# A change to a kernel

A Trainium2 kernel in Tile. Each change is traced through the code before it is run; then its result is given, and at the end why.

## The inputs

From the reference program:

~~~python
D_MODEL = 1024
BATCH = 1
SEQ = 1024
DEPTH = 2
N_MEM = 256
X_HEADS = 4
X_HEAD_DIM = 128
X_WIDTH = X_HEADS * X_HEAD_DIM
MLA_HEADS = 12
QK_NOPE = 128
QK_ROPE = 64
V_HEAD = 128
Q_LORA = 384
KV_LORA = 256
ROPE_THETA = 10000.0
MIX_WIDTH = MLA_HEADS * V_HEAD
INNER = MIX_WIDTH + X_WIDTH
RWKV_HEAD = 64
RWKV_HEADS = MIX_WIDTH // RWKV_HEAD
DECAY_LORA = 64
ICLR_LORA = 64
GN_EPS = 64e-5
NORM_EPS = 1e-6
Q_BLOCK = 128
N_MIXERS = 2
N_MLA = (DEPTH + 1) // 2
N_RWKV = DEPTH // 2
MLA_IN = Q_LORA + KV_LORA + QK_ROPE + X_WIDTH + INNER
RWKV_SHIFT = 3 * MIX_WIDTH + DECAY_LORA + ICLR_LORA
RWKV_IN = RWKV_SHIFT + X_WIDTH + INNER
kernel_name = 'hybrid_mla_rwkv7_memxattn_gated'
_first_inputs = setup_inputs
_narrow_inputs = setup_inputs
~~~

The reference program's inputs, by name, type and shape:

~~~text
x: float32 [1, 1024, 1024]
mem: float32 [1, 256, 1024]
positions: int32 [1, 1024]
norm_g: float32 [2, 1024]
mem_norm_g: float32 [2, 1024]
w_mem_kv: float32 [2, 1024, 1024]
w_in_mla: float32 [1, 1024, 3264]
mla_q_norm_g: float32 [1, 384]
mla_kv_norm_g: float32 [1, 256]
mla_w_uq: float32 [1, 384, 2304]
mla_w_ukv: float32 [1, 256, 3072]
w_in_rwkv: float32 [1, 1024, 7296]
rwkv_mu: float32 [1, 4736]
rwkv_w0: float32 [1, 1536]
rwkv_w2: float32 [1, 64, 1536]
rwkv_a0: float32 [1, 1536]
rwkv_a2: float32 [1, 64, 1536]
rwkv_k_k: float32 [1, 1536]
rwkv_k_a: float32 [1, 1536]
rwkv_r_k: float32 [1, 1536]
rwkv_gn_w: float32 [1, 1536]
rwkv_gn_b: float32 [1, 1536]
w_out: float32 [2, 2048, 1024]
final_g: float32 [1024]
~~~

## The kernel

This version passes the check below. Parts that the changes do not touch are left out, as marked.

~~~python
from contextlib import ExitStack
import numpy as np
import concourse.bass as bass
from concourse import mybir
F32 = mybir.dt.float32
F32R = mybir.dt.float32r
BF16 = mybir.dt.bfloat16
I32 = mybir.dt.int32
AF = mybir.ActivationFunctionType
ALU = mybir.AluOpType
AX = mybir.AxisListType
PSUM = bass.MemoryType.PSUM
DRAM = bass.MemoryType.DRAM
P = 128
T = 512
S = 1024
D = 1024
NH = 12
C0 = float(np.exp(-0.5))
S0 = (10, 10, 0)
B0 = 12
MH = (13, 14, 15, 16)
EG = 1
F0 = ((20, 4), (21, 4), (22, 4), (23, 8), (24, 13))
F1 = ((25, 12), (26, 16))
ATT_SCALE = float(192.0 ** -0.5)
MEM_SCALE = float(128.0 ** -0.5)
NEG = -1.0e30
TWO_PI = 6.283185307179586
HALF_PI = 1.5707963267948966
RC1 = 6.28125
RC2 = float(np.float32(round((TWO_PI - RC1) * 2.0**21) / 2.0**21))
RC3 = float(np.float32(TWO_PI - RC1 - RC2))
CCOL, CONES, CI, CB, CAM, CU = 0, 8, 136, 264, 392, 648
NCST = CU + 256
PNG, PMG, PFG, PQG, PKVG, PMU, PW0 = 0, 16, 32, 40, 43, 45, 82
PA0, PKK, PKA, PRK, PGW, PGB = PW0 + 12, PW0 + 24, PW0 + 36, PW0 + 48, PW0 + 60, PW0 + 72
NPRM = PW0 + 84
def interleave(*gens):
    live = [[0, n, g] for g, n in gens]
    while live:
        it = min(live, key=lambda x: (x[0] + 1) / x[1])
        it[0] += 1
        if next(it[2], "end") == "end":
            live.remove(it)
class Build:
    def __init__(self, tc, A, st):
        self.tc, self.nc, self.A = tc, tc.nc, A
        self.n = 0
        pool = lambda name, bufs, **kw: st.enter_context(tc.tile_pool(name=name, bufs=bufs, **kw))
        self.const = pool("const", 1)
        self.wp = pool("w", 4)
        self.w2p = pool("w2", 1)
        self.ws = pool("ws", 4)
        self.smp = pool("sm", 4)
        self.heap = pool("heap", 54)
        self.heap2 = pool("heap2", 12)
        self.mmp = pool("mmp", 2, space=PSUM)
        self.dram = pool("dram", 1, space=DRAM)
        self.ysp = [None, None]
        dt = lambda s: self.dram.tile([P, T], F32, tag=s, name=s)
        self.mkd = [[dt(f"mk{l}{i}") for i in range(2)] for l in range(2)]
        self.mvd = [[dt(f"mv{l}{i}") for i in range(2)] for l in range(2)]
        self.carry = [self.dram.tile([P, P], F32, tag=f"cr{p}", name=f"cr{p}") for p in range(NH)]
        self.setup()
    def name(self, s):
        self.n += 1
        return f"{s}_{self.n}"
    def g(self, shape=(P, T), dt=F32, s="g"):
        return self.heap.tile(list(shape), dt, tag="g", name=self.name(s))
    def e(self, s, dt=F32):
        return self.heap2.tile([P, T], dt, tag="e", name=self.name(s))
    def c(self, shape, dt, s):
        return self.const.tile(list(shape), dt, tag=s, name=s)
# ... lines 75 to 90 left out
    def pc(self, i):
        return self.prm[:, i : i + 1]
    def split(self, hi, lo, src):
        self.nc.scalar.copy(hi, src)
        self.nc.vector.tensor_sub(lo, src, hi.bitcast(F32))
    def split_scaled(self, src, scale, s):
        hi, lo = self.g(dt=F32R, s=s + "h"), self.g(dt=F32R, s=s + "l")
        self.nc.scalar.activation(hi[:], src, AF.Copy, scale=scale)
        self.nc.vector.scalar_tensor_tensor(lo[:], src, scale, hi[:].bitcast(F32), ALU.mult, ALU.subtract)
        return hi, lo
    def split_g(self, src, s):
        hi, lo = self.g(dt=F32R, s=s + "h"), self.g(dt=F32R, s=s + "l")
        self.split(hi[:], lo[:], src)
        return hi, lo
    def weights(self, src, cols=1024):
        nc = self.nc
        res = []
        for c in range(0, cols, T):
            n = min(T, cols - c)
            raw = self.wp.tile([P, T], F32, tag="wr", name=self.name("wr"))
            hi = self.ws.tile([P, T], F32R, tag="wh", name=self.name("wh"))
            lo = self.ws.tile([P, T], F32R, tag="wl", name=self.name("wl"))
            nc.sync.dma_start(raw[:, :n], src[:, c : c + n])
            nc.scalar.copy(hi[:, :n], raw[:, :n])
            nc.gpsimd.tensor_sub(lo[:, :n], raw[:, :n], hi[:, :n].bitcast(F32))
            res.append((hi, lo))
        return res
    def mm3(self, ps, a, b, start, stop):
        mm = self.nc.tensor.matmul
        mm(ps, a[0], b[0], start=start, stop=False)
        mm(ps, a[0], b[1], start=False, stop=False)
        mm(ps, a[1], b[0], start=False, stop=stop)
    def mmt(self):
        return self.mmp.tile([P, T], F32, tag="mm", name=self.name("mm"))
    def gemm(self, ps, w, x, K, cw=128):
        per = T // cw
        for k in range(K):
            hi, lo = w[k // per]
            o = (k % per) * cw
            self.mm3(ps, (hi[:, o : o + cw], lo[:, o : o + cw]), x[k], k == 0, k == K - 1)
    def squares(self, acc, x, N=T):
        nc = self.nc
        if acc is None:
            acc = self.g(s="sqa")
            nc.scalar.activation(acc[:, :N], x, AF.Square)
        else:
            sq = self.g(s="sqb")
            nc.scalar.activation(sq[:, :N], x, AF.Square)
            nc.vector.tensor_add(acc[:, :N], acc[:, :N], sq[:, :N])
        return acc
    def rstd(self, acc, width, aux, N=T):
        nc = self.nc
        ps = aux()
        nc.tensor.matmul(ps[:, :N], self.ones, acc[:, :N], start=True, stop=True)
        std = self.g(s="std")
        nc.scalar.activation(std[:, :N], ps[:, :N], AF.Sqrt, bias=self.eps_n, scale=1.0 / width)
        r = self.g(s="rstd")
        nc.vector.reciprocal(r[:, :N], std[:, :N])
        return r
    def normed(self, x, gcol, r, N=T):
        t = self.g(s="nrm")
        self.nc.vector.scalar_tensor_tensor(t[:, :N], x, self.pc(gcol), r[:, :N], ALU.mult, ALU.mult)
        return t
    def mem_norm(self, l, aux):
        nc, A = self.nc, self.A
        raw = []
        for i in range(4):
            t = self.g(s="memr")
            nc.sync.dma_start(t[:], A["memT"][:, i * T : (i + 1) * T])
            raw.append(t)
        half = lambda k: raw[k // 2][:, (k % 2) * 256 : (k % 2) * 256 + 256]
        acc = None
        for k in range(8):
            acc = self.squares(acc, half(k), 256)
        r = self.rstd(acc, D, aux, 256)
        ms = []
        for i in range(4):
            t = self.g(s="mn")
            for j in range(2):
                k = 2 * i + j
                nc.vector.scalar_tensor_tensor(
                    t[:, j * 256 : j * 256 + 256], half(k), self.pc(PMG + l * 8 + k), r[:, :256], ALU.mult, ALU.mult
                )
            hi, lo = self.split_g(t[:], "m")
            for j in range(2):
                ms.append((hi[:, j * 256 : j * 256 + 256], lo[:, j * 256 : j * 256 + 256]))
        return ms
    def mem_kv(self, l, ms):
        nc, A = self.nc, self.A
        mk, mv = [], []
        for h in range(4):
            if h % 2 == 0:
                mk.append(self.g([P, 2, 256], s="mk"))
            w = self.weights(A["wmk"][l, h])
            ps = self.mmt()
            self.gemm(ps[:, :256], w, ms, 8)
            nc.scalar.copy(mk[-1][:, h % 2, :], ps[:, :256])
        for cb in range(2):
            ws = self.weights(A["wmv"][l, cb, 0]) + self.weights(A["wmv"][l, cb, 1])
            ps = self.mmt()
            for mb in range(2):
                for k in range(8):
                    hi, lo = ws[k // 2]
                    o = (k % 2) * 256
                    m = tuple(x[:, mb * P : mb * P + P] for x in ms[k])
                    self.mm3(
                        ps[:, mb * 256 : mb * 256 + 256], m, (hi[:, o : o + 256], lo[:, o : o + 256]), k == 0, k == 7
                    )
            t = self.g(s="mv")
            nc.scalar.copy(t[:], ps[:])
            mv.append(t)
        for i, t in enumerate(mk):
            nc.sync.dma_start(self.mkd[l][i][:].rearrange("p (h m) -> p h m", h=2), t[:])
        for i, t in enumerate(mv):
            nc.sync.dma_start(self.mvd[l][i][:], t[:])
    def softmax(self, segs, out=None):
        nc = self.nc
        sm = self.smp.tile([P, 8], F32, tag="sm", name=self.name("sm"))
        n = len(segs)
        for i, (ps, own, _) in enumerate(segs):
            nc.vector.tensor_reduce(sm[:, i : i + 1], ps[:, :own], AX.X, ALU.max, negate=True)
# ... lines 212 to 221 left out
        for p, (ps, own, _) in zip(out, segs):
            nc.vector.tensor_scalar_mul(p[:, :own], p[:, :own], sm[:, 4:5])
        return out
    def mem_attn(self, l, h, q, s_tile, pt_tile, o_tile):
        nc = self.nc
        raw = self.g(s="mkr")
        nc.sync.dma_start(raw[:, :256], self.mkd[l][h // 2][:, h % 2 * 256 : h % 2 * 256 + 256])
        src = self.mvd[l][h // 2][:].rearrange("p (b c) -> p b c", b=2)[:, :, h % 2 * P : h % 2 * P + P]
        nc.sync.dma_start(raw[:, 256:].rearrange("p (b c) -> p b c", b=2), src)
        k = self.g(dt=F32R, s="mks")
        self.split(k[:, :256], k[:, 256:], raw[:, :256])
        k = (k[:, :256], k[:, 256:])
        v = self.g([P, 2, 2, P], F32R, s="mvs")
        self.split(v[:, 0], v[:, 1], raw[:, 256:].rearrange("p (b c) -> p b c", b=2))
        pr = []
        for j in range(4):
# ... lines 238 to 244 left out
        for mb in range(2):
            pt = pt_tile()
            for j in range(4):
                nc.tensor.transpose(pt[:, j * P : j * P + P], pr[j][:, mb * P : mb * P + P], self.ident)
            hl = self.split_g(pt[:], "mpt")
            self.mm3(ps_o[:], (v[:, 0, mb, :], v[:, 1, mb, :]), (hl[0][:], hl[1][:]), mb == 0, mb == 1)
        return ps_o
    def out_proj(self, l, hf, xin, fin, ring, tile, groups=((12, 16), (0, 4), (4, 8), (8, 12)), direct=None):
        nc, A = self.nc, self.A
        xs, acc = [], None
        for k0, k1 in groups:
            raw, ys = [], []
            for k in range(k0, k1):
                t = direct(k) if direct else None
                if t is None:
                    t = self.g(s="yr")
                    nc.sync.dma_start(t[:], self.ysp[l][k][hf][:])
                raw.append(t)
            for t in raw:
                hi, lo = ring(s="yh", dt=F32R), ring(s="yl", dt=F32R)
                self.split(hi[:], lo[:], t[:])
                ys.append((hi[:], lo[:]))
            n = (k1 - k0) * P
            for m in range(8):
                if k0 == groups[0][0]:
                    xs.append(self.g(s="xr"))
                    nc.sync.dma_start(xs[m][:], xin(m, hf))
                o = m % 2 * T + k0 % 4 * P
                ws = self.weights(A["wo"][l, k0 // 4, m // 2][:, o : o + n], n)
                ps = tile()
                self.gemm(ps[:], ws, ys, k1 - k0)
                nc.vector.tensor_add(xs[m][:], ps[:], xs[m][:])
                if k0 == groups[-1][0]:
                    acc = self.squares(acc, xs[m][:])
                    fin(m, xs[m], acc)
                yield
    def norm_split(self, xs, acc, gcol, aux, second=0):
        nc = self.nc
        r = self.rstd(acc, D, aux)
        for k, x in enumerate(xs):
            nc.vector.scalar_tensor_tensor(x[:], x[:], self.pc(gcol + k), r[:], ALU.mult, ALU.mult)
            hi, lo = ((self.e if k < second else self.g)(s=s, dt=F32R) for s in ("xnh", "xnl"))
            self.split(hi[:], lo[:], x[:])
            yield hi[:], lo[:]
    def layer0(self):
        nc, A, tc = self.nc, self.A, self.tc
        with ExitStack() as st:
            pool = lambda name, bufs, **kw: st.enter_context(tc.tile_pool(name=name, bufs=bufs, **kw))
            lp = pool("l0", 1)
            psb = pool("l0b", 3, space=PSUM)
            pst = pool("l0t", 2, space=PSUM)
            pso = pool("l0o", 1, space=PSUM)
            b_tile = lambda: psb.tile([P, T], F32, tag="b", name=self.name("b"))
            t_tile = lambda: pst.tile([P, T], F32, tag="pt", name=self.name("pt"))
            o_tile = lambda: pso.tile([P, T], F32, tag="po", name=self.name("po"))
            tl = lambda shape, dt, s: lp.tile(list(shape), dt, tag=s, name=s)
            xn, rx = [], []
            def load_x(hf):
                raws = [self.g(s="x") for _ in range(8)]
                for k, t in enumerate(raws):
                    nc.sync.dma_start(t[:], A["xT"][k * P : k * P + P, hf * T : hf * T + T])
                yield
                acc, xs = None, []
                xn.append(xs)
                for k, t in enumerate(raws):
                    hi, lo, g = self.g(dt=F32R, s="xh"), self.g(dt=F32R, s="xl"), self.pc(PNG + k)
                    nc.scalar.activation(hi[:], t[:], AF.Copy, scale=g)
                    nc.vector.scalar_tensor_tensor(lo[:], t[:], g, hi[:].bitcast(F32), ALU.mult, ALU.subtract)
                    acc = self.squares(acc, t[:])
                    xs.append((hi[:], lo[:]))
                    if k == 7:
                        rx.append(self.rstd(acc, D, b_tile))
                    yield
            def proj(i, hfs=(0, 1)):
                w = self.weights(A["wu0"][i])
                res = []
                for hf in hfs:
                    ps = self.mmt()
                    self.gemm(ps[:], w, xn[hf], 8)
                    t = self.e("u")
                    nc.vector.tensor_mul(t[:], ps[:], rx[hf][:])
                    res.append(t)
                return res
            raw = [[None] * 6 for _ in range(2)]
            def low(hf):
                for i in range(6):
                    w = self.weights(A["wu0"][i])
                    ps = self.mmt()
                    self.gemm(ps[:], w, xn[hf], 8)
                    t = raw[hf][i] = self.e("c")
                    nc.scalar.copy(t[:], ps[:])
                    nc.vector.tensor_mul(t[:], t[:], rx[hf][:])
                    yield
            def lora(i0, n, gcol, hf, alloc):
                acc = None
                for t in raw[hf][i0 : i0 + n]:
                    acc = self.squares(acc, t[:])
                r = self.rstd(acc, n * P, b_tile)
                res = []
                for i, t in enumerate(raw[hf][i0 : i0 + n]):
                    nc.vector.scalar_tensor_tensor(t[:], t[:], self.pc(gcol + i), r[:], ALU.mult, ALU.mult)
                    hi, lo = (alloc(f"c{x}{i0 + i}{hf}") for x in "hl")
                    self.split(hi[:], lo[:], t[:])
                    res.append((hi[:], lo[:]))
                return res
            cos, sin = tl([P, S], F32, "cos"), tl([P, S], F32, "sin")
            def tables(hf):
                pi = self.heap.tile([P, T], I32, tag="g", name=self.name("pos"))
                nc.sync.dma_start(pi[:], A["pos"][:, hf * T : hf * T + T].broadcast_to([P, T]))
                ang, n = self.g(s="ang"), self.g(s="rn")
                nc.vector.tensor_copy(ang[:], pi[:])
                nc.vector.tensor_scalar_mul(ang[:], ang[:], self.col(0))
                nc.vector.tensor_scalar_mul(n[:], ang[:], 1.0 / TWO_PI)
                ni = self.heap.tile([P, T], I32, tag="g", name=self.name("ni"))
                nc.vector.tensor_copy(ni[:], n[:])
                nc.vector.tensor_copy(n[:], ni[:])
                for rc in (RC1, RC2, RC3):
                    nc.vector.scalar_tensor_tensor(ang[:], n[:], -rc, ang[:], ALU.mult, ALU.add)
                for sg in (1.0, -1.0):
                    nc.vector.tensor_scalar(n[:], ang[:], sg, TWO_PI / 2, ALU.mult, ALU.is_gt)
                    nc.vector.scalar_tensor_tensor(ang[:], n[:], -sg * TWO_PI, ang[:], ALU.mult, ALU.add)
                nc.vector.tensor_scalar(ang[:], ang[:], 3.1415925, -3.1415925, ALU.min, ALU.max)
                sl = slice(hf * T, hf * T + T)
                nc.scalar.activation(sin[:, sl], ang[:], AF.Sin)
                nc.vector.tensor_scalar_mul(sin[:, sl], sin[:, sl], self.col(4))
                nc.vector.scalar_tensor_tensor(n[:], ang[:], -1.0, ang[:], ALU.mult, ALU.max)
                nc.scalar.activation(cos[:, sl], n[:], AF.Sin, bias=self.col(3), scale=-1.0)
            def rope(q, hf):
                sl = slice(hf * T, hf * T + T)
                sw, t = self.g(s="rs"), self.g(s="rt")
                for b in range(4):
                    nc.sync.dma_start(sw[32 * b : 32 * b + 32, :], q[32 * (b ^ 1) : 32 * (b ^ 1) + 32, :])
                nc.vector.tensor_mul(t[:], q[:], cos[:, sl])
                nc.gpsimd.tensor_mul(sw[:], sw[:], sin[:, sl])
                nc.vector.tensor_add(t[:], t[:], sw[:])
                return t
            idb, msk = tl([P, P], BF16, "idb"), tl([P, P], BF16, "msk")
            self.ysp[0] = [[self.dram.tile([P, T], F32, tag=f"y0_{k}_{hf}", name=f"y0_{k}_{hf}") for hf in range(2)] for k in range(16)]
            gsp = [[self.dram.tile([P, T], F32, tag=f"g0_{k}_{hf}", name=f"g0_{k}_{hf}") for hf in range(2)] for k in range(16)]
            cq, ckv, kr = [], [], []
            def lows(hf):
                cq.append(lora(0, 3, PQG, hf, lambda s: tl([P, T], F32R, s)))
                yield
                ckv.append(lora(3, 2, PKVG, hf, lambda s: self.g(dt=F32R, s=s)))
                yield
                kr.append(self.split_g(rope(raw[hf][5], hf)[:], "kr"))
                yield
            for _ in load_x(0):
                pass
            later = load_x(1)
            next(later)
            steps = low(0)
            next(steps)
            next(steps)
            nc.sync.dma_start(self.cst[:, CI:], A["cst"][:, CI:])
            nc.vector.tensor_copy(idb[:], self.ident)
            nc.gpsimd.memset(msk[:], 0.0)
            nc.gpsimd.affine_select(
                out=msk[:], in_=msk[:], pattern=[[-1, P]], compare_op=ALU.is_ge, fill=NEG, base=0, channel_multiplier=1
            )
            interleave((later, 8), (steps, 4))
            def gate(m):
                res = proj(10 + m)
                for t in res:
                    nc.scalar.activation(t[:], t[:], AF.Silu)
                return res
            def mem_heads():
                for h in range(4):
                    qs = [self.split_scaled(t[:], MEM_SCALE, "qm") for t in proj(6 + h)]
                    yield
                    gates = gate(12 + h)
                    yield
                    for hf in range(2):
                        q = (qs[hf][0][:], qs[hf][1][:])
                        po = self.mem_attn(0, h, q, b_tile, t_tile, o_tile)
                        y = self.g(s="y")
                        nc.vector.tensor_mul(y[:], po[:], gates[hf][:])
                        nc.sync.dma_start(self.ysp[0][12 + h][hf][:], y[:])
                        yield
            def gates():
                for m in range(12):
                    for hf, t in enumerate(gate(m)):
                        nc.sync.dma_start(gsp[m][hf][:], t[:])
                    yield
            tables(0)
            steps = low(1)
            interleave((steps, 3), (lows(0), 3))
            ms, early = [], gates()
            def memory():
                ms.extend(self.mem_norm(0, b_tile))
                yield
                tables(1)
                yield
            interleave((steps, 3), (memory(), 2))
            for _ in range(2):
                next(early)
            self.mem_kv(0, ms)
            interleave((mem_heads(), 16), (early, 10), (lows(1), 9))
            heads = [dict() for _ in range(NH)]
            def project(h):
                hp, hd = h // 2, heads[h]
                rot = []
                if h % 2 == 0:
                    w = self.weights(A["wuq"][12 + hp], 384)
                    hd["qr"], heads[h + 1]["qr"] = [], []
                    for hf in range(2):
                        ps = self.mmt()
                        self.gemm(ps[:], w, cq[hf], 3)
                        q = self.g(s="rq")
                        nc.scalar.activation(q[:], ps[:], AF.Copy, scale=ATT_SCALE)
                        rot.append(rope(q, hf))
                        yield
                hd["qn"], hd["kn"] = [], []
                w = self.weights(A["wuq"][h], 384)
                for hf in range(2):
                    ps = self.mmt()
                    self.gemm(ps[:], w, cq[hf], 3)
                    hd["qn"].append(self.split_scaled(ps[:], ATT_SCALE, "qn"))
                    yield
                w = self.weights(A["wkn"][h], 256)
                for hf in range(2):
                    ps = self.mmt()
                    self.gemm(ps[:], w, ckv[hf], 2)
                    hd["kn"].append(self.split_g(ps[:], "kn"))
                    yield
                for t in rot:
                    a, b = self.g(dt=F32R, s="qsa"), self.g(dt=F32R, s="qsb")
                    nc.scalar.copy(a[0:64, :], t[0:64, :])
                    nc.scalar.copy(b[64:128, :], t[64:128, :])
                    nc.vector.tensor_sub(a[64:128, :], t[0:64, :], a[0:64, :].bitcast(F32))
                    nc.vector.tensor_sub(b[0:64, :], t[64:128, :], b[64:128, :].bitcast(F32))
                    hd["qr"].append(a)
                    heads[h + 1]["qr"].append(b)
                if h % 2 == 0:
                    w = self.weights(A["wv"][hp], 512)[0]
                    hd["v"] = heads[h + 1]["v"] = []
                    for tb in range(4):
                        ps = self.mmt()
                        for j in range(2):
                            t0 = (tb % 2 * 2 + j) * P
                            for k in range(2):
                                c = ckv[tb // 2][k]
                                self.mm3(
                                    ps[:, j * 256 : j * 256 + 256],
                                    (c[0][:, t0 : t0 + P], c[1][:, t0 : t0 + P]),
                                    (w[0][:, k * 256 : k * 256 + 256], w[1][:, k * 256 : k * 256 + 256]),
                                    k == 0,
                                    k == 1,
                                )
                        hd["v"].append(self.split_g(ps[:], "v"))
                        yield
            def scores(h, gq):
# ... lines 497 to 500 left out
                for j in range(2):
# ... lines 502 to 506 left out
                    for kh in range((nk + T - 1) // T):
# ... lines 508 to 510 left out
                        kn = hd["kn"][kh]
                        ps = b_tile()
                        o = ps[:, :n]
                        mm(o, qh, kn[0][:, :n], start=True, stop=False)
                        mm(o, qh, kn[1][:, :n], start=False, stop=False)
                        mm(o, ql, kn[0][:, :n], start=False, stop=False)
                        mm(o, qs, kr[kh][0][:, :n], start=False, stop=False)
                        last = k0 + full == nk
                        mm(o, qs, kr[kh][1][:, :n], start=False, stop=not last)
                        if last:
                            mm(ps[:, own - k0 - P : own - k0], idb[:], msk[:], start=False, stop=True)
                        segs.append((ps, min(T, own - k0), full))
                    res.append(self.softmax(segs, [self.e("p") for _ in segs]))
                return res
            def values(h, gq, pr):
                hd = heads[h]
# ... lines 527 to 531 left out
                for kb2 in range(nk // 256):
                    pt = t_tile()
                    for i in range(2):
                        for j in range(2):
                            o, kb = i * 256 + j * P, kb2 * 2 + i
                            src = pr[j][kb // 4][:, kb % 4 * P : kb % 4 * P + P]
                            nc.tensor.transpose(pt[:, o : o + P], src, self.ident)
                    hl = self.split_g(pt[:], "pt")
                    for i in range(2):
                        kb = kb2 * 2 + i
# ... lines 542 to 554 left out
            def attend():
                tasks = [(h, gq) for h in range(NH) for gq in range(4)]
                ahead = 2
                prs = [scores(*t) for t in tasks[:ahead]]
                for i, t in enumerate(tasks):
                    if i + ahead < len(tasks):
                        prs.append(scores(*tasks[i + ahead]))
                    yield
                    values(*t, prs[i])
                    yield
            for _ in project(0):
                pass
            for _ in project(1):
                pass
            att = attend()
            for h in range(NH):
                nxt = project(h + 2) if h + 2 < NH else iter(())
                for i in range(8):
                    next(att)
                    next(nxt, None)
                for _ in nxt:
                    pass
    def layer1(self, x1, first, second):
        nc, A, tc = self.nc, self.A, self.tc
        with ExitStack() as st:
            pool = lambda name, bufs, **kw: st.enter_context(tc.tile_pool(name=name, bufs=bufs, **kw))
# ... lines 581 to 587 left out
            a_tile = lambda: psa.tile([P, T], F32, tag="a", name=self.name("a"))
            b_tile = lambda: psb.tile([P, T], F32, tag="b", name=self.name("b"))
            c_tile = lambda: psc.tile([P, T], F32, tag="c", name=self.name("c"))
            y_tile = lambda: psy.tile([P, T], F32, tag="y", name=self.name("y"))
            x_tile = lambda: psx.tile([P, T], F32, tag="x", name=self.name("mm"))
            tl = lambda shape, dt, s: lp.tile(list(shape), dt, tag=s, name=s)
            rmask = tl([P, T], BF16, "rmask")
            nc.gpsimd.memset(rmask[:], 1.0)
            nc.gpsimd.memset(rmask[:].rearrange("p (c t) -> p c t", t=64)[:, :, 0:1], 0.0)
            prev = tl([P, 37], F32, "prev")
            nc.vector.memset(prev[:], 0.0)
            ARs = [tl([P, 8, 256], F32, f"AR{i}") for i in range(3)]
            XTs = [tl([P, 8, 64], F32, f"XT{i}") for i in range(2)]
            U2 = tl([P, 4, P], F32, "U2")
            for t in ARs + XTs + [U2]:
                nc.gpsimd.memset(t[:], 0.0)
            self.ysp[1] = [[self.dram.tile([P, T], F32, tag=f"y1_{k}_{hf}", name=f"y1_{k}_{hf}") for hf in range(2)] for k in range(16)]
            am = self.cst[:, CAM : CAM + 256]
            env = dict(rmask=rmask, am=am, ip=ip, a_tile=a_tile, b_tile=b_tile, c_tile=c_tile, y_tile=y_tile)
            xns, twa = [None, None], [tl([P, T], F32R, f"twa{i}") for i in range(2)]
            items = [dict(AR=ARs[i % 3], XT=XTs[i % 2], U2=U2, p=i % NH, hf=i // NH, twa=twa) for i in range(2 * NH)]
            def proj(i, hf, tile=self.mmt):
                w = self.weights(A["wu1"][i])
                ps = tile()
                self.gemm(ps[:], w, xns[hf], 8)
                return ps
            def shifted(i, hf):
                ps = proj(i, hf)
                t = self.g(s="u")
                nc.scalar.activation(t[:], ps[:], AF.Copy, scale=self.omu[:, i : i + 1])
                mu = self.pc(PMU + i)
                nc.vector.scalar_tensor_tensor(t[:, 1:], ps[:, : T - 1], mu, t[:, 1:], ALU.mult, ALU.add)
                pv = prev[:, i : i + 1]
                nc.vector.scalar_tensor_tensor(t[:, 0:1], pv, mu, t[:, 0:1], ALU.mult, ALU.add)
                if hf == 0:
                    nc.vector.tensor_copy(pv, ps[:, T - 1 :])
                return t
            def begin(hf):
                def load(k):
                    t = self.g(s="x1")
                    nc.sync.dma_start(t[:], x1(k, 1))
                    return t
                xs = first[0][0] if hf == 0 else map(load, range(8))
                xns[hf] = []
                for x in self.norm_split(xs, first[hf][1], PNG + 8, a_tile, 6 * hf):
                    xns[hf].append(x)
                    yield
            def low_rank(hf):
                wa, (tw, ta) = shifted(36, hf), twa
                nc.scalar.activation(wa[0:64, :], wa[0:64, :], AF.Tanh)
                nc.scalar.copy(tw[0:64, :], wa[0:64, :])
                nc.scalar.copy(ta[64:128, :], wa[64:128, :])
                nc.vector.tensor_sub(tw[64:128, :], wa[0:64, :], tw[0:64, :].bitcast(F32))
                nc.vector.tensor_sub(ta[0:64, :], wa[64:128, :], ta[64:128, :].bitcast(F32))
            def gate(m, hf, tile=self.mmt):
                ps = proj(41 + m, hf, tile)
                sg = self.g(s="sg")
                nc.scalar.activation(sg[:], ps[:], AF.Silu)
                return sg
            def gated(m, hf, mix, sg):
                nc.vector.tensor_mul(sg[:], mix, sg[:])
                nc.sync.dma_start(self.ysp[1][m][hf][:], sg[:])
            def project(i):
                d = items[i]
                for j, n in enumerate("rkv"):
                    d[n] = shifted(12 * j + d["p"], d["hf"])
                    yield
            def early_gates(*its):
                for i in its:
                    items[i]["sg"] = gate(items[i]["p"], items[i]["hf"])
                    yield
            def scan(i):
                d = items[i]
                if "sg" not in d:
                    d["sg"] = gate(d["p"], d["hf"])
                    yield
                yield from self.scan(d, env)
                nc.sync.dma_start(self.ysp[1][d["p"]][d["hf"]][:], d["sg"][:])
                yield
            def mem_head(h, hf):
                ps = proj(37 + h, hf, x_tile)
                q = self.split_scaled(ps[:], MEM_SCALE, "qm")
                yield
                sg = gate(12 + h, hf, x_tile)
                yield
                po = self.mem_attn(1, h, (q[0][:], q[1][:]), a_tile, a_tile, x_tile)
                gated(12 + h, hf, po[:], sg)
            def finish(hf):
                res = [[], None]
                def fin(m, t, acc):
                    res[0].append(t)
                    res[1] = acc
                groups = ((12, 16), (0, 4), (4, 8)) + (((8, 12),) if hf == 0 else ((8, 10), (10, 11), (11, 12)))
                direct = lambda k: items[NH + k]["sg"] if hf == 1 and 8 <= k < 12 else None
                yield from self.out_proj(1, hf, x1, fin, self.g, lambda: (self.mmt if now[0] >= N else x_tile)(), groups, direct)
                r = self.rstd(res[1], D, self.mmt)
                for m, x in enumerate(res[0]):
                    nc.vector.scalar_tensor_tensor(x[:], x[:], self.pc(PFG + m), r[:], ALU.mult, ALU.mult)
                    nc.sync.dma_start(A["out"][m * P : m * P + P, hf * T : hf * T + T], x[:])
                yield
            def part(gen, n):
                for _ in range(n):
                    next(gen, None)
                    yield
            N, now = 2 * NH, [0]
            stages = [(project, 4), (lambda i: self.prep(items[i], env), 18), (lambda i: self.invert(items[i], env), 13), (scan, 13)]
            extra = {}
            add = lambda step, gen, n: extra.setdefault(step, []).append((gen, n + 1))
            for step, n in enumerate(S0):
                add(step, part(second, n), n)
            halves = [finish(0), finish(1)]
            for h in range(4):
                add(8 + h, mem_head(h, 0), 3)
# ... lines 701 to 704 left out
            for step, n in F0:
                add(step, part(halves[0], n), n)
            for step, n in F1:
                add(step, part(halves[1], n), n)
            interleave((part(second, B0), B0), (begin(0), 8))
            low_rank(0)
            other = begin(1)
            add(NH - 1, part(other, 6), 6)
            for step in range(N + 3):
                now[0] = step
                if step == NH:
                    for _ in other:
                        pass
                gens = []
                for i, (f, n) in reversed(list(enumerate(stages))):
                    if 0 <= step - i < N:
                        gens.append((f(step - i), n))
                interleave(*gens, *extra.get(step, []))
                if step == NH:
                    low_rank(1)
            for g in halves:
                for _ in g:
                    pass
    def prep(self, d, env):
        p, r, k, v, AR = (d[x] for x in ("p", "r", "k", "v", "AR"))
# ... lines 730 to 732 left out
        mm = nc.tensor.matmul
        V, G, ACT = nc.vector, nc.gpsimd, nc.scalar
        ck = lambda t: t[:].rearrange("p (c t) -> p c t", t=64)
        w2, wh, wl = (self.w2p.tile([P, 256], dt, tag=s, name=self.name(s)) for s, dt in (("w2", F32), ("w2h", F32R), ("w2l", F32R)))
# ... lines 737 to 751 left out
        n = self.smp.tile([P, 8], F32, tag="n", name=self.name("n"))
# ... lines 753 to 778 left out
        f = self.smp.tile([P, 16], F32, tag="f", name=self.name("f"))
# ... lines 780 to 789 left out
        BK = [self.g([P, 4, P], s="BK") for _ in range(2)]
        SAV, BKT, AM = [], [], []
# ... lines 792 to 829 left out
        sysd = self.dram.tile([2, 16, 32, 32], F32, tag=f"sys{p % 2}", name=self.name("sysd"))
# ... lines 831 to 842 left out
    def invert(self, d, env):
        XT, U2, inv, sysd = (d[x] for x in ("XT", "U2", "inv", "sysd"))
        A21 = inv[0:32]
        ip, b_tile = env["ip"], env["b_tile"]
        nc = self.nc
        mm = nc.tensor.matmul
        V, G, ACT = nc.vector, nc.gpsimd, nc.scalar
        As = ip.tile([P, 32, 32], F32, tag="As", name=self.name("As"))
# ... lines 851 to 854 left out
        U = ip.tile([P, 32, 8], F32, tag="U", name=self.name("U"))
        tmp = ip.tile([P, 32, 8], F32, tag="tmp", name=self.name("tmp"))
        E = V
# ... lines 858 to 870 left out
        for ih in range(2):
            yield
            ps = b_tile()
            for i in range(4):
                nc.tensor.transpose(ps[0:32, i * P : i * P + P], U[:, :, ih * 4 + i], self.ident)
# ... lines 876 to 887 left out
        for hd in range(2):
            r0 = hd * 64
            for b in range(2):
# ... lines 891 to 893 left out
                )
        ps = b_tile()
        for g4 in range(4):
            mm(
# ... lines 898 to 904 left out
        for q in range(4):
            ACT.copy(
                M1[32 * q : 32 * q + 32], ps[32 * q : 32 * q + 32, :].rearrange("p (g f) -> p g f", f=P)[:, :, 32 * q : 32 * q + 32]
            )
        ps = b_tile()
        for g4 in range(4):
            mm(ps[0:32, g4 * P : g4 * P + P], M1[:, g4, :], U2[:, g4, :], start=True, stop=True)
# ... lines 912 to 914 left out
    def scan(self, d, env):
        p, hf, AR, XT, f, SAV, BKT, AM, bonus = (d[x] for x in ("p", "hf", "AR", "XT", "f", "SAV", "BKT", "AM", "bonus"))
        c_tile, y_tile = env["c_tile"], env["y_tile"]
        nc = self.nc
        mm = nc.tensor.matmul
        V, G, ACT = nc.vector, nc.gpsimd, nc.scalar
        ck = lambda t: t[:].rearrange("p (c t) -> p c t", t=64)
        S0 = self.g([P, 4, P], s="S0")
        cur = S0[:, 0, :]
        if hf == 0:
            G.memset(cur, 0.0)
# ... lines 926 to 928 left out
        Y = self.g([P, 4, P], s="yT")
        for i in range(2):
            py = y_tile()
            for j in range(4):
# ... lines 933 to 937 left out
                gm = self.smp.tile([P, P], F32, tag="gm", bufs=2, name=self.name("gm"))
# ... lines 939 to 948 left out
                sc = self.smp.tile([P, P], F32, tag="sc", bufs=3, name=self.name("sc"))
                ACT.activation(sc[:], cur, AF.Copy, scale=fc)
                cur = S0[:, (c + 1) % 4, :]
                V.scalar_tensor_tensor(cur, pn[:, :P], fc, sc[:], ALU.mult, ALU.add)
                if c == 7 and hf == 0:
                    nc.sync.dma_start(self.carry[p][:], cur)
                yield
            src = py[:].rearrange("p (a c f) -> p a c f", a=2, c=2)
            for b in range(2):
                for hd in range(2):
                    ACT.copy(
                        Y[b * 64 : b * 64 + 64, 2 * i : 2 * i + 2, hd * 64 : hd * 64 + 64],
                        src[hd * 64 : hd * 64 + 64, :, b, hd * 64 : hd * 64 + 64],
                    )
        yg = Y[:].rearrange("p i (h v) -> p (i h) v", h=2)
        m = self.smp.tile([P, 16], F32, tag="m", name=self.name("m"))
        wide = lambda x: x.unsqueeze(2).broadcast_to([P, 8, 64])
        V.tensor_reduce(m[:, 0:8], yg, AX.X, ALU.add)
        V.scalar_tensor_tensor(yg, wide(m[:, 0:8]), -1.0 / 64, yg, ALU.mult, ALU.add)
        ys = self.g([P, 8, 64], s="ys")
        ACT.activation(ys[:], yg, AF.Square)
        V.tensor_reduce(m[:, 8:16], ys[:], AX.X, ALU.add)
        ACT.activation(m[:, 8:16], m[:, 8:16], AF.Sqrt, bias=self.eps_g, scale=1.0 / 64)
        V.reciprocal(m[:, 8:16], m[:, 8:16])
        G.tensor_tensor(out=yg, in0=yg, in1=wide(m[:, 8:16]), op=ALU.mult)
        ps = y_tile()
        for i in range(4):
            nc.tensor.transpose(ps[:, i * P : i * P + P], Y[:, i, :], self.ident)
        sg = d["sg"]
        V.scalar_tensor_tensor(bonus[:], ps[:], self.pc(PGW + p), bonus[:], ALU.mult, ALU.add)
        V.scalar_tensor_tensor(sg[:], bonus[:], self.pc(PGB + p), sg[:], ALU.add, ALU.mult)
def trunk(tc, A):
    with ExitStack() as st:
        b = Build(tc, A, st)
        nc = b.nc
        b.layer0()
        x1d = [[b.dram.tile([P, T], F32, tag=f"x1_{m}_{hf}", name=f"x1_{m}_{hf}") for hf in range(2)] for m in range(8)]
        xT = lambda m, hf: A["xT"][m * P : m * P + P, hf * T : hf * T + T]
        x1 = lambda m, hf: x1d[m][hf][:]
        first = [[[], None], [[], None]]
        def keep(hf):
            def fin(m, t, acc):
                nc.sync.dma_start(x1(m, hf), t[:])
                first[hf][0].append(t)
                first[hf][1] = acc
            return fin
        halves = [b.out_proj(0, hf, xT, keep(hf), b.e, b.mmt) for hf in range(2)]
        def memory():
            ms = b.mem_norm(1, b.mmt)
            yield
            yield
            b.mem_kv(1, ms)
            yield
        interleave((halves[0], 32), (memory(), 5))
        b.layer1(x1, first, halves[1])
def host_constants():
    f = np.float32
    c = np.zeros((P, NCST), f)
    i = np.arange(P)
    c[:, CI : CI + P] = np.eye(P)
    c[:, CONES : CONES + P] = 1.0
    blk = (i[:, None] // 64 == i[None, :] // 64).astype(f)
    c[:, CB : CB + P] = blk
    s, t = i % 64, i % 64
    c[:, CAM : CAM + P] = s[:, None] < t[None, :]
    c[:, CAM + P : CAM + 256] = s[:, None] <= t[None, :]
    u = np.zeros((P, 32, 8), f)
    for p in range(P):
        for n in range(8):
            u[p, 4 * n + p % 4, n] = 1.0
    c[:, CU : CU + 256] = u.reshape(P, 256)
    freq = np.power(10000.0, (-np.arange(0, 64, 2, dtype=f) / f(64)).astype(np.float64)).astype(f)
    c[:, CCOL] = np.tile(freq, 4)
    c[:, CCOL + 1] = 1e-6
    c[:, CCOL + 2] = 64e-5
    c[:, CCOL + 3] = HALF_PI
    c[:, CCOL + 4] = np.where(i % 64 < 32, -1.0, 1.0)
    return c
def layout(inp):
    a = {k: np.asarray(v) for k, v in inp.items()}
    con = np.ascontiguousarray
    def blocks(w, cw=128):
        K, N = w.shape[0] // P, w.shape[1] // cw
        return con(w.reshape(K, P, N, cw).transpose(2, 1, 0, 3).reshape(N, P, K * cw))
    d = {}
    d["xT"] = con(a["x"][0].T)
    d["memT"] = con(a["mem"][0].T.reshape(8, P, 256).transpose(1, 0, 2).reshape(P, 2048))
    d["pos"] = con(a["positions"].reshape(1, S))
    eo = np.concatenate([np.arange(0, 64, 2), np.arange(1, 64, 2)])
    w = a["w_in_mla"][0]
    cols = np.concatenate([np.arange(640), 640 + eo, 640 + eo, np.arange(704, 3264)])
    d["wu0"] = blocks(w[:, cols])
    w = a["mla_w_uq"][0].reshape(384, NH, 192)
    nope = w[:, :, :128].reshape(384, NH * P)
    rope = w[:, :, 128:][:, :, eo].reshape(384, NH * 64)
    d["wuq"] = blocks(np.concatenate([nope, rope], axis=1))
    w = a["mla_w_ukv"][0].reshape(256, NH, 256)
    d["wkn"] = blocks(w[:, :, :128].reshape(256, NH * P))
    d["wv"] = blocks(w[:, :, 128:].reshape(256, NH * P), 256)
# ... lines 1048 to 1053 left out
    w2, a2 = (a["rwkv_" + n][0].reshape(64, NH, P).transpose(1, 0, 2) for n in ("w2", "a2"))
# ... lines 1055 to 1059 left out
    d["cst"] = host_constants()
    return d
def kernel(**inputs):
    import concourse.bacc as bacc
# ... lines 1064 to 1067 left out
    for name, a in layout(inputs).items():
        key = f"in_{name}_dram"
        arrays[key] = a
        aps[name] = nc.dram_tensor(key, a.shape, mybir.dt.from_np(a.dtype), kind="ExternalInput").ap()
    aps["out"] = nc.dram_tensor("out_0_dram", (D, S), F32, kind="ExternalOutput").ap()
    with tile.TileContext(nc) as tc:
        trunk(tc, aps)
    r = run_bass_kernel_spmd(nc, [arrays], core_ids=[0])
    return np.ascontiguousarray(r.results[0]["out_0_dram"].T).reshape(1, S, D)
~~~

## The check

Each version is built for the chip and then run in the instruction-level simulator with its race detector on. The run must end, and the outputs must be finite and agree with the reference within bounds. A version can fail by a data race, a semaphore race, a deadlock, NaN or inf, wrong values, a read of memory that it has not written, or a refusal by the build. The simulator fills memory that was never written with NaN and refuses most reads of bytes that still belong to an earlier tile. Tile gives a tile its slot at its first write; tiles of one tag take their slots in the order in which the code first writes them, while other ready work may be reordered; a deadlock over slots is found when the kernel is built.

## Change 1, to the kernel above

~~~diff
--- before.py
+++ after.py
@@ -17,8 +17,8 @@
 D = 1024
 NH = 12
 C0 = float(np.exp(-0.5))
-S0 = (10, 10, 0)
-B0 = 12
+S0 = (8,8,6)
+B0 = 10
 MH = (13, 14, 15, 16)
 EG = 1
 F0 = ((20, 4), (21, 4), (22, 4), (23, 8), (24, 13))
@@ -151,7 +151,7 @@
         t = self.g(s="nrm")
         self.nc.vector.scalar_tensor_tensor(t[:, :N], x, self.pc(gcol), r[:, :N], ALU.mult, ALU.mult)
         return t
-    def mem_norm(self, l, aux):
+    def mem_load(self, aux):
         nc, A = self.nc, self.A
         raw = []
         for i in range(4):
@@ -162,8 +162,9 @@
         acc = None
         for k in range(8):
             acc = self.squares(acc, half(k), 256)
-        r = self.rstd(acc, D, aux, 256)
-        ms = []
+        return half, self.rstd(acc, D, aux, 256)
+    def mem_norm(self, l, half, r):
+        nc, ms = self.nc, []
         for i in range(4):
             t = self.g(s="mn")
             for j in range(2):
@@ -429,17 +430,21 @@
             tables(0)
             steps = low(1)
             interleave((steps, 3), (lows(0), 3))
-            ms, early = [], gates()
+            mem, ms, early = [], [], gates()
             def memory():
-                ms.extend(self.mem_norm(0, b_tile))
+                mem.extend(self.mem_load(b_tile))
+                ms.append(self.mem_norm(0, *mem))
                 yield
                 tables(1)
                 yield
             interleave((steps, 3), (memory(), 2))
             for _ in range(2):
                 next(early)
-            self.mem_kv(0, ms)
-            interleave((mem_heads(), 16), (early, 10), (lows(1), 9))
+            self.mem_kv(0, ms[0])
+            ms.append(self.mem_norm(1, *mem))
+            next(early)
+            self.mem_kv(1, ms[1])
+            interleave((mem_heads(), 16), (early, 9), (lows(1), 9))
             heads = [dict() for _ in range(NH)]
             def project(h):
                 hp, hd = h // 2, heads[h]
@@ -993,13 +998,8 @@
                 first[hf][1] = acc
             return fin
         halves = [b.out_proj(0, hf, xT, keep(hf), b.e, b.mmt) for hf in range(2)]
-        def memory():
-            ms = b.mem_norm(1, b.mmt)
-            yield
-            yield
-            b.mem_kv(1, ms)
-            yield
-        interleave((halves[0], 32), (memory(), 5))
+        for _ in halves[0]:
+            pass
         b.layer1(x1, first, halves[1])
 def host_constants():
     f = np.float32
~~~

### Trace

**Step 1. The diff, hunk by hunk.**
- Constants: `S0` goes from (10, 10, 0) to (8, 8, 6) and `B0` from 12 to 10. They set how many steps of `second` (layer 0's `out_proj` for half 1) run at layer 1's steps 0, 1, 2 and before them.
- `mem_norm` splits into `mem_load(aux)` (four `memr` tiles, squares, rstd; returns `half, r`) and `mem_norm(l, half, r)` (tiles `mn`, `mh`, `ml`). All are tag "g" of `heap`, 54 slots.
- `layer0.memory`: the pair `half, r` is stored in `mem`, and `ms` becomes a list of results.
- After `mem_kv(0, ms[0])`: `mem_norm(1, *mem)`, one `next(early)`, `mem_kv(1, ms[1])`. The weight given to `early` falls from 10 to 9.
- `trunk`: the old layer 1 memory generator goes, and `halves[0]` runs alone.

**Step 2. Do the new `S0` and `B0` cover `second`?**
`out_proj` yields once per m in each of four groups, so 4 × 8 = 32 times. Old: 12 + 10 + 10 + 0 = 32. New: 10 + 8 + 8 + 6 = 32. The last piece is at step 2. `begin(1)` first reads `x1(k, 1)` and `first[1][1]` from its addition at step NH − 1 = 11, so the producer is traced earlier. Step 2 does carry more ring tiles beside `prep` and `invert`, whose lines are partly left out, so slot pressure there cannot be summed.

**Step 3. Do the names and generator counts fit?**
`mem.extend(self.mem_load(b_tile))` leaves `mem = [half, r]`, and `*mem` matches `(l, half, r)`. `ms.append(...)` stores the list, read as `ms[0]` and later `ms[1]`. `gates()` yields 12 times: two plus one are taken, leaving 9, which is the new weight. Before, two were taken and 10 were left. `half` is a closure over `raw`, so it still resolves after `mem_load` returns. The gain index `PMG + l * 8 + k` with l = 1 reaches 31, below `PFG` = 32.

**Step 4. Who writes `mkd[1]` and `mvd[1]` now?**
`mem_kv(1, ms[1])` runs in layer 0 and stores them by DMA. The tiles are made in `Build.__init__` from pool `dram`, each with its own tag, and only `mem_kv` writes them. `mem_head(h, hf)` in layer 1 reads them by the same handles through `mem_attn(1, ...)`, and the printed loads name `self.mkd[l][h // 2]`. Write and read are both on tracked tiles, so this closes.

**Step 5. Which "g" tiles live on entry to `memory()`?**
The question is whether `raw` and `r`, now needed until `mem_norm(1)`, still fit in 54 slots.
- `load_x(0)` and `load_x(1)` each append eight `(hi, lo)` pairs: 16 + 16 = 32. The `x` tiles end with their squares. `gate` and `mem_heads` call `proj` over both halves later, reading `xn[0]` and `xn[1]`, so all 32 stay.
- `rx` holds one `rstd` tile per half, read in `proj`: 2. Running total 34.
- `lows(0)`: `cq` comes from `tl`, pool `lp`, so it costs none. `ckv` is `lora(3, 2, ...)` with `alloc` = `self.g`: 2 × 2 = 4. `kr` is one `split_g`: 2. `project` reads `ckv` and `scores` reads `kr`, both later. Total 40.
- `raw[hf][i]` is `self.e("c")`, the other heap. `interleave` drops a generator only when it returns "end", so `lows(0)` and `low(1)` have both been run out; no later g use is hidden there.

**Step 6. `mem_load` and `mem_norm(0)` by hand.**
`memr` × 4: 44. `sqa`, `sqb` and `std` are temporary and can be released once the matmul, the add and the reciprocal have read them. `r` stays: 45.

First trip, i = 0: `mn` 46, `mh` 47, `ml` 48, then `mn` is released, leaving 47. Middle trip, i = 2, starts at 49 and reaches 52, leaving 51. Last trip, i = 3: `mn` 52, `mh` 53, `ml` 54, exactly the pool. After `mn` is released, 53 are live. So `mem_norm(0)` itself fits.

In the old code each `memr` tile had its last reader in its own trip. The last trip there is 40 + one `memr` + `r` + six old outputs + `mn` + `mh` + `ml` = 51, and 48 remain afterwards. The passing count agrees with 54.

**Step 7. `tables(1)`, traced next inside the same `memory()`.**
The live 53 are 32 + 2 + 6 + 4 (`memr`) + 1 (`r`) + 8 (`ms[0]`). Then:
- `nc.sync.dma_start(pi[:], A["pos"]...)` first-writes `pi`: slot 54, the last one.
- `nc.vector.tensor_copy(ang[:], pi[:])` first-writes `ang` and reads `pi`. It needs a 55th slot, while `pi` cannot be released before this very copy has run.

In the old code `pi`, `ang`, `n` and `ni` took the count from 48 to at most 52, so this place had room.

**Step 8. Can some other ready work free a slot before `ang`?**
Each holder is tested.
- The eight `ms[0]` tiles end only after every gemm of `mem_kv(0)`. That function must evacuate with `nc.scalar.copy(mk[-1][:, h % 2, :], ps[:, :256])`. `mk` is tag "g" and written after `ang` in the code, so it cannot take a slot ahead of it. Pool `mmp` has two buffers, so at most a couple of products can start before the unevacuated banks stop the rest. The `mv` gemms, which read all of `ms[0]`, are therefore never finished.
- The four `memr` tiles and `r` end in `mem_norm(1, *mem)`, which first-writes an `mn` tile of the same tag, also behind `ang`.
- The 32 `xn` tiles and two `rx` tiles have readers in `mem_heads`, whose `split_scaled` takes g tiles behind `ang`. The two `next(early)` calls write tiles of the e heap and release none of `xn`.
- `ckv` and `kr` have readers in `project` and `scores`, further behind.

No holder can end, and `pi` waits on `ang`. The cycle is closed on every schedule: `ang` waits for a release, and every release waits on an instruction that needs `ang`'s slot or one after it. Any g tile kept by the unseen `setup` would only raise the count.

**Step 9. Remaining places, briefly.**
Were `tables(1)` passed, `mem_kv(0)` would allocate two `mk` and two `mv` tiles with `raw` and `r` still held; after `ms[0]` ends this has space. In `trunk`, removing the generator drops both `mem_norm(1)` and `mem_kv(1)`, and their results are made in step 4, so no reader loses its writer. Operands are of the same kinds as before: DMA on sync, `scalar_tensor_tensor` on Vector with SBUF tiles, matmul into PSUM. No byte growth arises, because `heap` keeps 54 slots.

**Step 10. Weighing.**
The step counts, names and DRAM hand-over close. The one certain fault is slot lifetime: keeping four `memr` tiles and `r` alive across `tables(1)` raises 48 live tiles to 53, and `pi` plus `ang` need 55 of 54. The slot scheduler meets this while building, before any simulated instruction. Pressure at layer 1's step 2 is only possible and comes later. The forecast is a deadlock over the slots of tag "g", found at the first write of `ang` in `tables(1)`.

Verdict before the run: it deadlocks (chance of passing: 4 in 100).

### Result

The version deadlocked.

~~~text
DeadlockException: Deadlock detected!
Tile U_2566_11686 (needed by I-11688, InstTensorCopy from kernel.py::863) is waiting for a slot of tag 'U' of pool 'l1i' (bufs=1); all of that tag's slots are held by U_2460_11137.
Tile w2_2550_11629 (needed by I-11632, InstDMACopy from kernel.py::742) is waiting for a slot of tag 'w2' of pool 'w2' (bufs=1); all of that tag's slots are held by w2_2452_11119.
Tile w2h_2453_11120 (needed by I-11123, InstTensorCopy from kernel.py::743) is waiting for a slot of tag 'w2h' of pool 'w2' (bufs=1); all of that tag's slots are held by w2h_2348_10671.
Tile ang_218_981 (needed by I-983, InstTensorCopy from kernel.py::356) is waiting for a slot of tag 'g' of pool 'heap' (bufs=54); all of that tag's slots are held by ch30_150_732, ch40_152_737, cl30_151_733, cl40_153_738, krh_164_790, krl_165_791, memr_190_914, memr_191_916, memr_192_918, memr_193_920, mh_206_954, mh_209_961, mh_212_968, mh_215_975, ml_207_955, ml_210_962, ml_213_969, ml_216_976, pos_217_979, rstd_110_547, rstd_204_949, rstd_35_264, xh_102_529, xh_105_536, xh_12_211, xh_15_218, xh_18_225, xh_21_232, xh_24_239, xh_27_246, xh_30_253, xh_60_368, xh_63_374, xh_74_421, xh_77_428, x [cut]
Tile mm_263_1231 (needed by I-1232, InstMatmult from kernel.py::120) is waiting for a slot of tag 'mm' of pool 'mmp' (bufs=2); all of that tag's slots are held by mm_248_1154, mm_255_1192.
Tile wh_272_1296 (needed by I-1299, InstTensorCopy from kernel.py::114) is waiting for a slot of tag 'wh' of pool 'ws' (bufs=4); all of that tag's slots are held by wh_258_1220, wh_261_1226, wh_265_1258, wh_268_1264.
Tile wr_285_1370 (needed by I-1373, InstDMACopy from kernel.py::113) is waiting for a slot of tag 'wr' of pool 'w' (bufs=4); all of that tag's slots are held by wr_271_1295, wr_274_1301, wr_277_1307, wr_280_1313.
If the tiles on a line above must be live at the same time, raise bufs= for their tag or give some of them another tag.
  line 1073, in kernel: with tile.TileContext(nc) as tc:
~~~

## Trying a fix

Steps 5 to 8 found the fault: `ang_218_981` waits for `heap` tag `g`, with 54 slots held by 53 tiles plus `pos_217_979`; the printed holder list is cut. The other lines likely follow from this wait. Step 9 misses that `mem_kv(0)` starts at 53 and adds four outputs.

~~~diff
--- before.py
+++ after.py
@@ -179,5 +179,5 @@
     def mem_kv(self, l, ms):
         nc, A = self.nc, self.A
-        mk, mv = [], []
+        mk = []
         for h in range(4):
             if h % 2 == 0:
@@ -187,4 +187,6 @@
             self.gemm(ps[:, :256], w, ms, 8)
             nc.scalar.copy(mk[-1][:, h % 2, :], ps[:, :256])
+            if h % 2 == 1:
+                nc.sync.dma_start(self.mkd[l][h // 2][:].rearrange("p (h m) -> p h m", h=2), mk[-1][:])
         for cb in range(2):
             ws = self.weights(A["wmv"][l, cb, 0]) + self.weights(A["wmv"][l, cb, 1])
@@ -200,9 +202,5 @@
             t = self.g(s="mv")
             nc.scalar.copy(t[:], ps[:])
-            mv.append(t)
-        for i, t in enumerate(mk):
-            nc.sync.dma_start(self.mkd[l][i][:].rearrange("p (h m) -> p h m", h=2), t[:])
-        for i, t in enumerate(mv):
-            nc.sync.dma_start(self.mvd[l][i][:], t[:])
+            nc.sync.dma_start(self.mvd[l][cb][:], t[:])
     def softmax(self, segs, out=None):
         nc = self.nc
@@ -433,8 +431,8 @@
             mem, ms, early = [], [], gates()
             def memory():
+                tables(1)
+                yield
                 mem.extend(self.mem_load(b_tile))
                 ms.append(self.mem_norm(0, *mem))
-                yield
-                tables(1)
                 yield
             interleave((steps, 3), (memory(), 2))
~~~

`tables(1)` now starts at 40 live tiles and needs at most 44. `mem_norm(0)` peaks at 54 and leaves 53. Each `mk` or `mv` tile then takes the one spare slot and is stored before the next is written. `mem_norm(1)` follows the last readers of `ms[0]`, so its waits can end. The open risk is slot pressure at layer 1's step 2, where `S0` now adds six pieces beside partly unseen stages; passing is more likely than not. Chance of passing: 77 in 100.

The patched version passed the check.

The run confirms that the patched version builds and passes with `S0` and `B0` as the change set them; it was not run on a chip. The patch cures the fault and keeps the shared load. It gives up running `tables(1)` behind the memory norm. Neither hunk was tested alone, so the need for the early stores is not proven. "Each `mk` or `mv` tile then takes the one spare slot" is false for the second `mv` tile: its copy follows the last read of `ms[0]`.

## Why change 1 failed

The deciding rule is that a first write needs a free slot of its tag, and tiles of one tag are first written in code order. It comes from the stated Tile behaviour and from the message. Before the change, the same `tables(1)` lines were protected because each `memr` tile and `r` ended with `mem_norm(0, ...)`, leaving 48 live tiles.

On a chip. The build stops while the instructions are being ordered, so no program exists and nothing reaches a chip.

The trace in hindsight. The forecast was right, by the real cause. Steps 5 to 8 decided it, and the message bears out step 8, that no ready work frees a slot.

A sentence of step 9 is false, and the verdict does not rest on it. It says of the `mk` and `mv` tiles "after `ms[0]` ends this has space", yet both `mk` tiles and the first `mv` tile are first written while all eight `ms[0]` tiles live. The first `mk` meets 53 live tiles, which leaves one slot. The patched version stores each of these tiles early and passed; whether the late stores would have freed the slot in time is not run.

Step 2's doubt about pressure under `S0` rested on left-out lines of `prep` and `invert`. It is settled for the patched version, which keeps (8, 8, 6) and passed.

To carry over. When a change keeps tiles for a second use, recount the live tiles of that tag at each first write between the two uses, including helpers such as `tables(1)` that the diff does not alter. A copy between two different tiles of one tag needs both slots at once.
